# A change to a kernel

A Trainium2 kernel in raw Bass. Each change is traced through the code before it is run; then its result is given, and at the end why.

## The inputs

From the reference program:

~~~python
D_MODEL = 1024
BATCH = 1
SEQ = 256
DEPTH = 2
N_MIXERS = 2
N_HEADS = 8
HEAD_DIM = D_MODEL // N_HEADS
ATTN_WIDTH = N_HEADS * HEAD_DIM
BLOCK = 256
TOPK_BLOCKS = 3
QUERY_CHUNK = 32
CONV_WIDTH = 3
D_FF = int(math.ceil((8 * D_MODEL / 3) / 256) * 256)
N_ATTN_LAYERS = (DEPTH + 1) // 2
N_CONV_LAYERS = DEPTH // 2
EPS = 1e-6
N_A_LAYERS = DEPTH // 2
N_B_LAYERS = DEPTH - N_A_LAYERS
MIX_W = D_MODEL
MEM_LEN = 256
MEM_HEADS = 4
MEM_HEAD_DIM = 64
MEM_W = MEM_HEADS * MEM_HEAD_DIM
SEQ_MIX_W = MIX_W - MEM_W
HGRN_EXPAND = 128
HGRN_HEADS = SEQ_MIX_W // HGRN_EXPAND
HGRN_DK = HGRN_EXPAND
HGRN_DV = SEQ_MIX_W // HGRN_HEADS
HGRN_CHUNK = 64
SB_HEAD_DIM = 64
SB_HEADS = SEQ_MIX_W // SB_HEAD_DIM
SB_BLOCK = 128
A_IN_W = 4 * SEQ_MIX_W + MEM_W
B_IN_W = SEQ_MIX_W + MEM_W
N_GROUPS = 4
EXPERTS_PER_GROUP = 4
N_EXPERTS = N_GROUPS * EXPERTS_PER_GROUP
TOP_K_IN_GROUP = 2
D_EXPERT = 256
DEEPNORM_ALPHA = (2 * DEPTH) ** 0.25
DEEPNORM_BETA = (8 * DEPTH) ** -0.25
def setup_inputs(seed=0):
    out = dict(first_inputs(seed))
    for name, value in second_inputs(seed + 1).items():
        if name != "x":
            out[name + "_2"] = value
    return out
def setup_inputs(seed=0):
    import zlib
    import numpy as np
    out = dict(_drawn_inputs(seed))
    spreads = {}
    factors = {'norm_mix': 3.464,
     'norm_ffn': 4.515,
     'q_gain': 8.0,
     'k_gain': 8.0,
     'mem_2': 3.461,
     'a_gnorm_2': 8.0,
     'w_mem_kv_2': 2.999,
     'b_group_2': 8.0,
     'b_router_2': 8.0}
    for name, (base, spread) in spreads.items():
        noise = np.random.default_rng([zlib.crc32(name.encode()), seed]).standard_normal(out[name].shape)
        drawn = base * np.exp(spread * noise) if base else spread * noise
        out[name] = __import__('jax').numpy.asarray(drawn.astype(out[name].dtype))
    for name, factor in factors.items():
        out[name] = (out[name] * factor).astype(out[name].dtype)
    return out
~~~

## The kernel

This version passes the check below. Parts that the changes do not touch are left out, as marked.

~~~python
from contextlib import ExitStack, contextmanager
import concourse.bass as bass
from concourse import mybir
F32 = mybir.dt.float32
F32R = mybir.dt.float32r
U8 = mybir.dt.uint8
I32 = mybir.dt.int32
ALU = mybir.AluOpType
ACT = mybir.ActivationFunctionType
AX = mybir.AxisListType
P = 128
S = 256
TT = S // P
D = 1024
KT = D // P
NC = 512
UK = 4
RAW = 6
SPL = 3
DEPTH = 2
HEADS = 8
FF = 2816
FW = 256
NFF = FF // FW
NEXP = 16
GRP = 4
NTILE = NEXP + GRP
MIX = 768
HG = MIX // P
# ... lines 30 to 33 left out
class Count:
    def __init__(self, sem):
        self.sem, self.n, self.per, self.it = sem, 0, 0, None
    def value(self, ahead=0):
        return self.n + ahead if self.it is None else self.it * self.per + (self.n + ahead)
    def up(self, by=1):
        self.n += by
        return self.value()
# ... lines 42 to 67 left out
PLAN = stream_plan()
# ... lines 69 to 71 left out
def build(nc, A, out):
    ctx = ExitStack()
    with ctx:
        def sb(name, shape, dt=F32):
            return ctx.enter_context(nc.sbuf_tensor(name, shape, dt))
        def sem(name):
            return ctx.enter_context(nc.semaphore(name))
        raw = [sb(f"raw{i}", [P, UK, NC]) for i in range(RAW)]
        wh = [sb(f"w_high{i}", [P, UK, NC], F32R) for i in range(SPL)]
        wl = [sb(f"w_low{i}", [P, UK, NC], F32R) for i in range(SPL)]
        xs = sb("x_rows", [P, TT, D])
# ... lines 83 to 88 stand in the diff
        ah = sb("act_high", [P, 2, S], F32R)
        al = sb("act_low", [P, 2, S], F32R)
        ident = sb("ident", [P, P])
        ones = sb("ones", [P, P])
# ... lines 93 to 128 left out
        sel_turned = tv[:, :, :].rearrange("p t d -> p (t d)")[:, 0:1280].rearrange("p (w t s) -> p w t s", w=GRP + 1, t=TT)
# ... lines 130 to 132 left out
        ps = ctx.enter_context(nc.psum_tensor("ps", [P, 8, 512], F32))
        raw_loaded = [sem(f"raw_loaded{i}") for i in range(RAW)]
        cols_loaded = sem("cols_loaded")
        small_loaded = sem("small_loaded")
        masks_loaded = sem("masks_loaded")
        x_loaded = sem("x_loaded")
        ada_first = [sem(f"ada_first{i}") for i in range(6)]
# ... lines 140 to 145 stand in the diff
        act_step = sem("act_step")
        dve_step = sem("dve_step")
        ada_used = sem("ada_used")
        ada_acc = sem("ada_acc")
        sc_ready = sem("sc_ready")
        mod_sums = sem("mod_sums")
        mod_taken = sem("mod_taken")
# ... lines 153 to 157 left out
        xt_ready = sem("xt_ready")
# ... lines 159 to 161 left out
        lin_evac = sem("lin_evac")
# ... lines 163 to 166 left out
        x_ready = sem("x_ready")
# ... lines 168 to 247 left out
        def mem_wave(l, w):
# ... lines 249 to 256 left out
            return dict(heads=heads, w=4 * P, spans=((0, S), (S, 2 * S)),
                        turns=((0, 0), (P, 2 * P), (2 * P, P), (3 * P, 3 * P)), blk=HG + w, nb=1, rows=64,
# ... lines 259 to 303 left out
        def _(sp):
# ... lines 305 to 337 left out
            def gate_up(wg, wu, c0, j):
                g, u = (w.rearrange("(k p) n -> p k n", p=P) for w in (wg, wu))
                for q, k in enumerate((0, UK)):
                    load(g[:, k:k + UK, c0], u[:, k:k + UK, c0],
                         lambda r: r[:, :, 0:FW], lambda r: r[:, :, FW:2 * FW], j + q)
            def down(wd, c0, j):
                d = wd[c0, :].rearrange("(k p) (h n) -> p k h n", p=P, h=2)
                load(d[:, 0, :, :], d[:, 1, :, :], lambda r: r[:, 0:2, :], lambda r: r[:, 2:4, :], j)
            def ffn(chunks, gu, dn):
                gu(0, 0)
                n[0] += 2
                loops, rest = divmod(chunks - 1, 2)
                with looped(sp, loops, {hsp: 6, lsp: 6}) as it:
                    for r in range(2):
                        gu(it * 2 + (r + 1), 3 * r)
                        dn(it * 2 + r, 3 * r + 2)
                n[0] += 6 * loops
                for c in range(2 * loops + 1, chunks):
                    gu(c, 0)
                    dn(c - 1, 2)
                    n[0] += 3
                dn(chunks - 1, 0)
                n[0] += 1
# ... lines 361 to 364 left out
            def moe(layer):
# ... lines 366 to 376 left out
                loops = (NEXP - 1) // 2
# ... lines 378 to 428 left out
            for t in range(TT):
                sp.wait_ge(x_ready, xrd.up())
                sp.dma_start(out.rearrange("b (t p) d -> p (b t) d", p=P)[:, t, :], xs[:, t, :]).then_inc(out_done, 16)
            sp.wait_ge(out_done, 32)
        @block.gpsimd
        def _(pool):
            used = Count(ada_used)
            def ada(layer, c0, c1):
                v = A["w_ada"][layer].rearrange("(k p) n -> p k n", p=P)
                def chunk(c):
                    for q in range(2):
                        pool.wait_ge(ada_used, used.up())
                        pool.dma_start(cring[:, q, :, :], v[:, q * UK:(q + 1) * UK, bass.ds(c * NC, NC)]) \
                            .then_inc(ada_loaded[q], 16)
                if layer == c0 == 0:
                    used.n = 5
                    chunk(4)
                    gate_rows(0)
                    c0 = 5
                with looped(pool, c1 - c0, {used: 2}) as it:
                    chunk(it + c0)
            def gate_rows(layer):
                for g, c0 in enumerate((2 * D, 5 * D)):
                    pool.dma_start(gb[:, g, :], A["b_ada"][layer:layer + 1, c0:c0 + D].to_broadcast([P, D])) \
                        .then_inc(row_loaded, 16)
            xrd = Count(x_ready)
            ada(0, 0, 12)
            ada(1, 0, 8)
# ... lines 457 to 462 stand in the diff
                pool.dma_start(lnv[:, 0, :], A[f"ln_{kind}_g_2"][layer:layer + 1, :].to_broadcast([P, D])) \
                    .then_inc(row_loaded, 16)
                pool.dma_start(lnv[:, 1, :], A[f"ln_{kind}_b_2"][layer:layer + 1, :].to_broadcast([P, D])) \
                    .then_inc(row_loaded, 16)
            def router_rows(layer):
                pool.dma_start(rw[:, :, 0:4], A["w_group_2"][layer].rearrange("(k p) n -> p k n", p=P)) \
                    .then_inc(row_loaded, 16)
                pool.dma_start(rw[:, :, 4:20], A["w_router_2"][layer].rearrange("(k p) n -> p k n", p=P)) \
                    .then_inc(row_loaded, 16)
                pool.dma_start(rbias[:, 0:4], A["b_group_2"][layer:layer + 1, :].to_broadcast([P, 4])) \
# ... lines 473 to 479 stand in the diff
            for dst, src in ((mstrict, "k_strict"), (nstrict, "k_nstrict"), (nones, "k_nones")):
                pool.dma_start(dst, A[src]).then_inc(row_loaded, 16)
# ... lines 482 to 488 stand in the diff
                for t in range(TT):
                    pool.tensor_tensor(xs[:, t, :], xs[:, t, :], lnv[:, 0, :], ALU.mult).then_inc(pool_step, 1)
                    pool.wait_ge(pool_step, pst.up())
                    pool.tensor_tensor(xs[:, t, :], xs[:, t, :], lnv[:, 1, :], ALU.add).then_inc(ln_applied if t else pool_step, 1)
# ... lines 493 to 495 left out
            ln_rows("ffn", 0)
# ... lines 497 to 502 left out
        def _(act):
# ... lines 504 to 508 left out
            def split(j=0, waited=False):
# ... lines 510 to 515 left out
                if u >= SPL and not waited:
                    act.wait_ge(unit_used, used.up())
                act.activation(wh[u % SPL][:, :, 0:w], raw[u % RAW][:, :, 0:w], ACT.Copy).then_inc(h_split, 1)
                hsp.up()
            def ahead(upto):
                while n[0] < upto + SPL:
                    split()
                    n[0] += 1
            xt, v, hhr = Count(xt_ready), Count(v_ready), Count(hh_ready)
            rtr, xrd, x0r = Count(root_ready), Count(x_ready), Count(x0_ready)
            evac = Count(lin_evac)
# ... lines 527 to 540 left out
            def ln_rest(scale0=True):
                if scale0:
                    act.wait_ge(stat_ready, stat.up())
                    act.activation(xs[:, 0, :], xs[:, 0, :], ACT.Identity, bias=st[:, 6:7], scale=st[:, 4:5]).then_inc(scaled0, 1)
# ... lines 545 to 548 left out
            def rms_stats(first=False):
                root_table()
                for t in range(TT):
                    if not first:
                        act.wait_ge(x_ready if t else x0_ready, (xrd if t else x0r).up())
                    act.activation(tv[:, t, :], xs[:, t, :], ACT.Square, accum_out=st[:, t:t + 1]).then_inc(act_step, 1)
# ... lines 555 to 558 left out
            def transposed_mod(scale, shift, taken):
                if taken:
                    act.wait_ge(mod_taken, taken)
                for g in range(0, 4, 2):
                    act.wait_ge(xt_ready, xt.up(2))
# ... lines 564 to 568 left out
                    for j in (g, g + 1):
                        act.activation(hh[:, 2 * j:2 * j + 2, :], bank_k(j), ACT.Copy).then_inc(hh_ready, 1)
                        hhr.up()
            def transposed():
                for g in range(4):
                    act.wait_ge(xt_ready, xt.up())
                    act.activation(hh[:, 2 * g:2 * g + 2, :], bank_k(g), ACT.Copy).then_inc(hh_ready, 1)
                    hhr.up()
# ... lines 577 to 587 left out
            def pair(b=0, e=2):
                return ps[:, 2 * (lin[0] % 2) + b:2 * (lin[0] % 2) + e, :]
            def chunk_ready(ph, c):
                ahead(PLAN[ph] + 2 * c + 1)
                act.wait_ge(unit_used, PLAN[ph] + 2 * c + 2)
# ... lines 593 to 605 left out
            def head_out(src, dst):
                act.wait_ge(o_ready, orr.up())
                act.activation(dst, src, ACT.Copy).then_inc(oh_ready, 1)
# ... lines 609 to 622 left out
            def heads(waves, banks, begun=0, between=None, after_exps=None):
                def turn_out(w):
# ... lines 625 to 627 left out
                    act.activation(turned(w, waves[w])[:, :, 0:c], ps[:, o:o + 2, 0:c], ACT.Copy).then_inc(pt_evac, 1)
# ... lines 629 to 641 left out
            for c in range(6):
# ... lines 643 to 646 left out
                if c < 4:
                    act.activation(FT[:, 4 * c:4 * c + 4, :].rearrange("p k t -> p (k t)"),
                                                  pair().rearrange("p a b -> p (a b)"), ACT.Copy).then_inc(act_step, 1)
# ... lines 650 to 652 left out
                    act.activation(sq, pair().rearrange("p a b -> p (a b)"), ACT.Square).then_inc(lin_evac, 1)
                    act.wait_ge(lin_evac, evac.up())
                else:
                    if c == 4:
                        qk_rs()
                    act.activation(tv[:, :, (c - 4) * NC:(c - 3) * NC], pair(), ACT.Copy).then_inc(lin_evac, 1)
                    act.wait_ge(lin_evac, evac.up())
# ... lines 660 to 663 left out
            def wo(ph):
                ahead(PLAN[ph] + 1)
                ahead(PLAN[ph] + 4)
            def norm_first(which, taken):
                rms_stats()
                transposed_mod(*mod(which), taken)
# ... lines 670 to 676 stand in the diff
                    silr.up()
                def high():
                    act.wait_ge(at_ready, atr.up())
                    act.activation(ah[:, :, :], ps[:, 2, :].rearrange("p (k t) -> p k t", k=2), ACT.Copy).then_inc(ah_ready, 1)
                    ahr.up()
                def chunk(j):
                    high()
                    split(j)
                    silu()
                    split(j + 1, True)
                    split(j + 2)
                ahead(PLAN[ph])
                assert n[0] == PLAN[ph] + SPL
                split()
# ... lines 691 to 702 stand in the diff
            ffn("ffn0", NFF)
            ahead(PLAN["win"])
            norm_first(0, 5)
            ptk = Count(lin_taken)
            for c in range(6):
                chunk_ready("win", c)
                if c < 2:
                    i = act.activation(FT[:, 4 * c:4 * c + 4, :].rearrange("p k t -> p (k t)"),
                                       pair().rearrange("p a b -> p (a b)"), ACT.Copy)
                else:
                    i = act.activation(Z[:, 0:1024] if c % 2 == 0 else Z[:, 1024:2048],
                                       pair().rearrange("p a b -> p (a b)"), ACT.Copy)
                i.then_inc(lin_evac, 1)
                act.wait_ge(lin_evac, evac.up())
                lin[0] += 1
                if c in (2, 3, 4, 5):
                    act.wait_ge(lin_taken, ptk.up())
            ahead(PLAN["wout"])
            for g in range(2):
                act.activation(hh[:, 4 * g:4 * g + 4, :], Z[:, 1024 * g:1024 * g + 1024].rearrange("p (k t) -> p k t", k=4), ACT.Copy).then_inc(hh_ready, 1)
# ... lines 723 to 733 stand in the diff
                act.activation(mv[:, l, :, :].rearrange("p b m -> p (b m)"), pair(1, 2).rearrange("p a b -> p (a b)"), ACT.Copy).then_inc(lin_evac, 1)
# ... lines 735 to 741 stand in the diff
                act.wait_ge(lin_evac if last else act_step, (evac if last else step).up())
            def rows(c0, w):
                act.activation(tv[:, :, c0:c0 + w], pair()[:, :, 0:w], ACT.Copy).then_inc(lin_evac, 1)
                act.wait_ge(lin_evac, evac.up())
# ... lines 746 to 787 left out
            def router_high(rows_need):
                act.wait_ge(row_loaded, rows_need)
                act.activation(rwh, rw, ACT.Copy).then_inc(rw_high, 1)
# ... lines 791 to 803 left out
            def outs_high(a):
                act.wait_ge(v_ready, v.up())
                act.activation(two_heads(hh, a), two_heads(sfx, a), ACT.Copy).then_inc(hh_ready, 1)
# ... lines 807 to 823 left out
            act.wait_ge(x_ready, xrd.up())
# ... lines 825 to 829 left out
            def moe(ph, scale, shift):
                def sort_in():
                    act.wait_ge(router_sums, rsum.up())
                    act.activation(rows_h, x_parts, ACT.Copy).then_inc(rows_high, 1)
# ... lines 834 to 846 left out
                def window_in(w, ks=slice(0, KT)):
                    if w >= 2:
                        act.wait_ge(scattered, sct.up())
                    act.activation(window_h(hh, w)[:, ks, :], in_windows[:, w, ks, :], ACT.Copy).then_inc(window_high, 1)
# ... lines 851 to 855 left out
                def high():
                    act.wait_ge(at_ready, atr.up())
                    act.activation(ah[:, :, 0:P], ps[:, 1, 0:S].rearrange("p (k s) -> p k s", k=2), ACT.Copy).then_inc(ah_ready, 1)
                    ahr.up()
                def turns_out():
                    act.wait_ge(sel_turns, stn.up())
                    act.activation(sel_turned[:, 0:4, :, :].rearrange("p w t s -> p (w t s)"),
                                   ps[:, 6:8, :].rearrange("p a c -> p (a c)"), ACT.Copy).then_inc(act_step, 1)
                    act.wait_ge(act_step, step.up())
                    act.activation(sel_turned[:, 4, :, :].rearrange("p t s -> p (t s)"), ps[:, 5, 0:S], ACT.Copy).then_inc(turns_taken, 1)
                    act.wait_ge(turns_taken, ttk.up())
                def over_in():
                    act.wait_ge(over_gathered, ovg.up())
                    act.activation(in_windows[:, GRP, :, :].rearrange("p k s -> p (k s)"),
                                   ps[:, 4:6, :].rearrange("p a c -> p (a c)"), ACT.Copy).then_inc(over_taken, 1)
                    act.wait_ge(over_taken, ovt.up())
                def turn_in(w):
                    act.activation(turn_r(w), sel_turned[:, w, :, :], ACT.Copy).then_inc(turn_high, 1)
                    thi.up()
                def y_part(h):
                    act.activation(window_h(hh, GRP)[:, 4 * h:4 * h + 4, :], ps[:, 2 + h, :].rearrange("p (k s) -> p k s", s=P),
                                   ACT.Copy).then_inc(y_high, 1)
# ... lines 878 to 984 left out
        def _(dve):
# ... lines 986 to 999 left out
            def ahead(upto):
                while n[0] < upto + SPL:
                    split()
                    n[0] += 1
# ... lines 1004 to 1043 left out
            msum, mtk = Count(mod_sums), Count(mod_taken)
# ... lines 1045 to 1075 left out
            def transposed_mod(scale, shift):
                for g in range(0, 4, 2):
                    dve.wait_ge(xt_ready, xt.up())
# ... lines 1079 to 1087 left out
            def transposed_plain():
                for g in range(4):
                    low(g)
                xt.n += 4
# ... lines 1092 to 1121 left out
            def head_low(src, h, dst):
                dve.wait_ge(oh_ready, ohr.up())
                dve.tensor_tensor(dst, src, h.bitcast(F32), ALU.subtract).then_inc(ol_ready, 1)
# ... lines 1125 to 1195 left out
            def add_gated(g, after):
                dve.wait_ge(row0_ready, r0r.up())
                for t in range(TT):
# ... lines 1199 to 1201 left out
                    dve.tensor_tensor(tv[:, t, :].rearrange("p (a n) -> p a n", a=2), y,
                                         gb[:, g, :].rearrange("p (a n) -> p a n", a=2), ALU.mult).then_inc(dve_step, 1)
                    dve.wait_ge(dve_step, step.up())
                    dve.tensor_tensor(xs[:, t, :], xs[:, t, :], tv[:, t, :], ALU.add).then_inc(x_ready if t else x0_ready, 1)
                    dve.wait_ge(x_ready if t else x0_ready, (xrd if t else x0r).up())
                ahead(PLAN[after] - 1)
            ahead(PLAN["wo0"] + 1)
            ahead(PLAN["wo0"] + 2)
            add_gated(0, "ffn0")
            mod_cols(0, 1, 3)
# ... lines 1212 to 1217 stand in the diff
                    for t in range(TT):
                        sil = Z[:, t * FW:(t + 1) * FW]
                        up = ps[:, t, FW:2 * FW]
                        dve.scalar_tensor_tensor(
                            Z[:, 512 + t * FW:512 + (t + 1) * FW], sil, weight(t, c), up, ALU.mult, ALU.mult).then_inc(act_ready, 1)
                        acr.up()
                def low_part():
                    dve.wait_ge(ah_ready, ahr.up())
                    dve.tensor_tensor(al[:, :, :], ps[:, 2, :].rearrange("p (k t) -> p k t", k=2),
                                                 ah[:, :, :].bitcast(F32), ALU.subtract).then_inc(a_split, 1)
                    asp.up()
                def chunk(c, j, between=None):
                    low_part()
                    if between:
                        between()
                    split(j)
                    split(j + 1)
                    product(c)
                    split(j + 2)
                ahead(PLAN[ph])
                split()
                product(0)
                split(1)
                n[0] += 2
# ... lines 1242 to 1251 stand in the diff
                with looped(dve, loops - peeled, per) as it:
                    for r in range(2):
                        chunk(it * 2 + (r + 1 + 2 * peeled), 3 * r, extra and (lambda: extra(r, it)))
                n[0] += 6 * (loops - peeled)
                for q in range(chunks - 1 - 2 * loops):
                    chunk(2 * loops + 1 + q, 0)
                    n[0] += 3
                low_part()
            def ada_in_loop(r, it):
                ada(0, 10 + r, ft_acc[:, bass.ds(it * 2 + r, 1), :].rearrange("p a n -> p (a n)"), it)
            ffn("ffn0", NFF, lambda t, c: 1.0, ada_in_loop)
# ... lines 1263 to 1267 left out
            evac, ptk = Count(lin_evac), Count(lin_taken)
# ... lines 1269 to 1271 left out
            for c in range(6):
# ... lines 1273 to 1280 left out
                dve.wait_ge(lin_evac, evac.up())
# ... lines 1282 to 1298 left out
            for g in range(2):
                dve.wait_ge(hh_ready, hhr.up())
                dve.tensor_tensor(hl[:, 4 * g:4 * g + 4, :], Z[:, 1024 * g:1024 * g + 1024].rearrange("p (k t) -> p k t", k=4),
                                            hh[:, 4 * g:4 * g + 4, :].bitcast(F32), ALU.subtract).then_inc(h_ready, 1)
                hr.up()
            wo("wout")
            add_gated(0, "ffn1")
            rms_apply()
            transposed_mod(*mod(1))
# ... lines 1308 to 1318 stand in the diff
            q, f, kk, g = FT[:, 0:6, :], FT[:, 6:12, :], FT[:, 6:12, :], FT[:, 12:18, :]
            for c in range(7):
                ahead(PLAN["a_in"] + 2 * c + 1)
                if c == 3:
                    dve.wait_ge(lin_evac, 17)
# ... lines 1324 to 1327 left out
                if c == 4:
                    dve.wait_ge(exp_ready, exr.up())
                    dve.scalar_tensor_tensor(pfx, f, 0.0, kd, ALU.min, ALU.subtract).then_inc(dve_step, 1)
# ... lines 1331 to 1362 left out
            for l in range(9):
                m = 2 ** max(l - 1, 0)
                for u in range(2):
                    hs = half_heads(u)
                    dve.wait_ge(lev_scores, levs.up())
                    if 1 <= l < 8:
                        qb, ka, nb = halves(qd[:, hs, :], m)[:, :, 1, :], halves(kk[:, hs, :], m)[:, :, 0, :], 3 * S // (2 * m)
                        dve.tensor_tensor(qb, qb, pair_decay(m, hs, 0).to_broadcast([P, nb, m]), ALU.mult).then_inc(dve_step, 1)
                        dve.wait_ge(dve_step, step.up())
                        dve.tensor_tensor(ka, ka, pair_decay(m, hs, 1).to_broadcast([P, nb, m]), ALU.mult).then_inc(dk_ready, 1)
# ... lines 1373 to 1385 left out
            def outs_low(a):
                dve.wait_ge(hh_ready, hhr.up())
                dve.tensor_tensor(two_heads(hl, a), two_heads(sfx, a), two_heads(hh, a).bitcast(F32), ALU.subtract).then_inc(ol_ready, 1)
# ... lines 1389 to 1397 left out
            def post_norm(after, last=False):
# ... lines 1399 to 1401 left out
                for t in range(TT):
# ... lines 1403 to 1415 left out
                    for a in range(2):
                        dve.bn_stats(st[:, 32 + 12 * t + 6 * a:38 + 12 * t + 6 * a], xs[:, t, a * 512:(a + 1) * 512]).then_inc(dve_step, 1)
# ... lines 1418 to 1420 left out
                if last:
                    dve.wait_ge(row_loaded, 368)
                    for t in range(TT):
                        x = xs[:, t, :]
                        dve.scalar_tensor_tensor(x, x, st[:, 56 + 2 * t:57 + 2 * t], lnv[:, 0, :], ALU.subtract, ALU.mult).then_inc(dve_step, 1)
# ... lines 1426 to 1429 left out
                        dve.scalar_tensor_tensor(x, x, st[:, 4 + t:5 + t], lnv[:, 1, :], ALU.mult, ALU.add).then_inc(x_ready, 1)
                        dve.wait_ge(x_ready, xrd.up())
# ... lines 1432 to 1435 left out
                dve.tensor_scalar(xs[:, 1, :], xs[:, 1, :], st[:, 58:59], st[:, 5:6], ALU.subtract, ALU.mult).then_inc(x_ready, 1)
                dve.wait_ge(x_ready, xrd.up())
# ... lines 1438 to 1441 left out
            def router_low():
                dve.wait_ge(rw_high, rwc.up())
                dve.tensor_tensor(rwl, rw, rwh.bitcast(F32), ALU.subtract).then_inc(rw_low, 1)
# ... lines 1445 to 1550 left out
            def moe(ph):
                def window_in(w, ks=slice(0, KT)):
                    dve.wait_ge(window_high, whi.up())
                    dve.tensor_tensor(window_h(hl, w)[:, ks, :], in_windows[:, w, ks, :], window_h(hh, w)[:, ks, :].bitcast(F32),
                                      ALU.subtract).then_inc(window_ready, 1)
# ... lines 1556 to 1561 left out
                def low_part():
                    dve.wait_ge(ah_ready, ahr.up())
                    dve.tensor_tensor(al[:, :, 0:P], ps[:, 1, 0:S].rearrange("p (k s) -> p k s", k=2),
                                      ah[:, :, 0:P].bitcast(F32), ALU.subtract).then_inc(a_split, 1)
                    asp.up()
                def y_out(w):
                    dve.wait_ge(y_high, yhi.up())
                    dve.tensor_tensor(window_h(hl, w), ps[:, 2:4, :].rearrange("p a (k s) -> p (a k) s", s=P),
                                      window_h(hh, w).bitcast(F32), ALU.subtract).then_inc(y_low, 1)
# ... lines 1571 to 1596 left out
                for h in range(2):
                    dve.wait_ge(y_high, yhi.up())
                    dve.tensor_tensor(window_h(hl, GRP)[:, 4 * h:4 * h + 4, :], ps[:, 2 + h, :].rearrange("p (k s) -> p k s", s=P),
                                      window_h(hh, GRP)[:, 4 * h:4 * h + 4, :].bitcast(F32), ALU.subtract).then_inc(y_low, 1)
# ... lines 1601 to 1615 left out
            def sb_soft(w):
                nb = sb_buf(w)
                diagonal = nb.rearrange("p a (c t) -> p a c t", c=3)[:, :, 0:3:2, :]
                dve.wait_ge(l_ready, lr.up())
                dve.scalar_tensor_tensor(nb, sb_scores(w), 0.0, nb, ALU.max, ALU.add).then_inc(dve_step, 1)
# ... lines 1621 to 1647 left out
        def _(pe):
            lsp, used = Count(l_split), Count(unit_used)
            n = [0]
            def mm3(o, h1, l1, h2, l2, start, stop):
                pe.matmul(o, h1, h2, start=start, stop=False, skip_group_check=True)
                pe.matmul(o, h1, l2, start=False, stop=False, skip_group_check=True)
                return pe.matmul(o, l1, h2, start=False, stop=stop, skip_group_check=True)
            def unit_rows(u, bank, k0, w, first, last, rows0=False, fresh=()):
                pe.wait_ge(l_split, lsp.up())
                for t in range(TT):
                    for k in range(UK):
                        tok = slice(t * P, (t + 1) * P)
                        if t == 0 and k in fresh:
                            pe.wait_ge(ol_ready, olr.up())
                        i = mm3(bank(t)[:, 0:w], hh[:, k0 + k, tok], hl[:, k0 + k, tok],
                                wh[u % SPL][:, k, 0:w], wl[u % SPL][:, k, 0:w],
                                first and k == 0, last and k == UK - 1)
                    if rows0 and t == 0:
                        i.then_inc(row0_ready, 1)
                        r0r.up()
                i.then_inc(unit_used, 1)
                used.up()
# ... lines 1670 to 1683 stand in the diff
            lin = [0]
            def chunk(kind, w=NC, fresh=False, between=None):
                if lin[0] >= 2:
                    pe.wait_ge(lin_evac, evac.up())
                pair = 2 * (lin[0] % 2)
                for q in range(2):
                    if kind == "rows":
                        unit_rows(n[0], lambda t: ps[:, pair + t, :], UK * q, w, q == 0, q == 1)
                    else:
                        pe.wait_ge(l_split, lsp.up())
                        unit_features(n[0], pair, w // P, UK * q, q == 0, q == 1, fresh).then_inc(unit_used, 1)
                        used.up()
                    n[0] += 1
                    if between and q == 0:
                        between()
                lin[0] += 1
# ... lines 1700 to 1708 left out
            def transposes(src):
                for g in range(4):
                    for k in range(2):
                        for t in range(TT):
                            c = (2 * g + k) * P
                            i = pe.transpose(ps[:, 4 + g, k * S + t * P:k * S + (t + 1) * P], src[:, t, c:c + P], ident[:, :])
                    i.then_inc(xt_ready, 1)
                    xt.up()
            usedd, msum, mtk = Count(ada_used), Count(mod_sums), Count(mod_taken)
            ft_acc = FT[:, :, :].rearrange("p (c a) t -> p c (a t)", a=2)
            def keep_busy(count, bank):
                for _ in range(count):
                    pe.matmul(ps[:, bank, 0:P], ones[:, :], ident[:, :], start=True, stop=True)
# ... lines 1722 to 1766 left out
            pe.wait_ge(mod_taken, mtk.up())
# ... lines 1768 to 1787 left out
            def heads(waves, banks, begun=0, after_scores=None):
                def turn(w):
                    pe.wait_ge(p_ready, pr.up())
                    if w:
                        pe.wait_ge(pt_evac, pte.value(1))
                    for a in range(2):
                        for x, y in waves[w]["turns"]:
                            i = pe.transpose(ps[:, banks["turned"] + a, y:y + P], prob(w)[:, a, x:x + P], ident[:, :])
                    i.then_inc(pt_ready, 1)
                    ptr.up()
# ... lines 1798 to 1824 left out
            for c in range(6):
                chunk("features" if c < 4 else "rows", fresh=c == 0, between=second_scores if c == 5 else None)
                if 1 <= c <= 4:
                    pe.wait_ge(lin_evac, c)
# ... lines 1829 to 1834 left out
                if c == 4:
                    pe.wait_ge(mod_taken, mtk.up())
# ... lines 1837 to 1839 left out
            pe.wait_ge(lin_evac, 6)
# ... lines 1841 to 1844 left out
            keep_busy(8, 0)
            pe.wait_ge(ada_used, usedd.up(8))
            mod_cols(0, 1, 3)
            keep_busy(8, 0)
            pe.wait_ge(xn_ready, xn.up())
# ... lines 1850 to 1856 stand in the diff
                        u = n[0] + j + q
                        for t in range(TT):
                            for k in range(UK):
                                bank_of_h(fresh and t == 0, k)
                                tok = slice(t * P, (t + 1) * P)
                                i = mm3(ps[:, t, :], hh[:, UK * q + k, tok], hl[:, UK * q + k, tok],
                                        wh[u % SPL][:, k, :], wl[u % SPL][:, k, :], q == 0 and k == 0, q == 1 and k == UK - 1)
                        i.then_inc(unit_used, 1)
                        used.up()
                def turn():
                    pe.wait_ge(act_ready, acr.up(2))
                    for k in range(2):
                        for t in range(TT):
                            i = pe.transpose(ps[:, 2, k * S + t * P:k * S + (t + 1) * P],
                                             Z[:, 512 + t * FW + k * P:512 + t * FW + (k + 1) * P], ident[:, :])
                    i.then_inc(at_ready, 1)
                    atr.up()
                def down(j, first, last):
                    pe.wait_ge(a_split, asp.up())
                    pe.wait_ge(l_split, lsp.up())
                    u = n[0] + j
                    for t in range(TT):
                        for k in range(2):
                            tok = slice(t * P, (t + 1) * P)
                            for h in range(2):
                                i = mm3(ps[:, 4 + 2 * t + h, :], ah[:, k, tok], al[:, k, tok],
                                        wh[u % SPL][:, 2 * k + h, :], wl[u % SPL][:, 2 * k + h, :],
                                        first and k == 0, last and k == 1)
                        if last and t == 0:
                            i.then_inc(row0_ready, 1)
                            r0r.up()
                    i.then_inc(unit_used, 1)
                    used.up()
                gate_up(0, fresh)
                n[0] += 2
                turn()
                gate_up(0)
                down(2, True, False)
                n[0] += 3
                turn()
# ... lines 1897 to 1903 stand in the diff
                        gate_up(3 * r)
                        down(3 * r + 2, False, False)
                n[0] += 6 * loops
                for _ in range(rest):
                    turn()
                    gate_up(0)
                    down(2, False, False)
                    n[0] += 3
                turn()
                if before_last:
                    before_last()
                down(0, False, True)
                n[0] += 1
            def ffn_gate(layer):
                pe.wait_ge(ada_used, usedd.up(4))
                mod_gate(layer, 1, 0)
# ... lines 1920 to 1926 left out
            pe.wait_ge(mod_taken, mtk.up(2))
            for c in range(6):
# ... lines 1929 to 1934 left out
                chunk("features", fresh=c == 0)
            pe.wait_ge(mod_taken, mtk.up(2))
            keep_busy(34, 6)
            pe.wait_ge(h_ready, hr.up(2))
            out_rows()
# ... lines 1940 to 1969 stand in the diff
            pe.wait_ge(lin_evac, lin[0])
            heads(MEM[0], LATE_BANKS)
            pe.wait_ge(ol_ready, olr.up(2))
            dqr, exr = Count(dk_ready), Count(exp_ready)
            q, kk = FT[:, 0:6, :], FT[:, 6:12, :]
            levs, levt = Count(lev_scores), Count(lev_taken)
            for l in range(9):
                for u in range(2):
# ... lines 1978 to 1982 left out
                    for j in range(3):
                        h = 3 * u + j
                        if l < 8:
                            for t in range(TT):
                                tok = slice(t * P, (t + 1) * P)
# ... lines 1988 to 2018 left out
            def after_norm(count, fill):
                keep_busy(fill, 0)
                for t in range(TT):
                    if t:
                        pe.wait_ge(x_ready, count)
                    else:
                        pe.wait_ge(scaled0, sc0.up())
                    for g in range(4):
# ... lines 2027 to 2029 left out
                        if t:
                            i.then_inc(xt_ready, 1)
                            xt.up()
            def router():
                keep_busy(8, 0)
                pe.wait_ge(rw_low, rwlr.up())
                for t in range(TT):
                    tok = slice(t * P, (t + 1) * P)
# ... lines 2038 to 2049 left out
            def moe(applied):
# ... lines 2051 to 2108 left out
                def gate_up(c):
                    w = c // GRP
                    for q in range(2):
                        if c % GRP == 0 and (q == 0 or c == 0):
                            pe.wait_ge(window_ready, wrd.up())
                        if c == 0 and q:
                            gate_in()
                        pe.wait_ge(l_split, lsp.up())
                        u = n[0]
                        for k in range(UK):
                            i = mm3(ps[:, 0, :], window_h(hh, w)[:, UK * q + k, :], window_h(hl, w)[:, UK * q + k, :],
                                    wh[u % SPL][:, k, :], wl[u % SPL][:, k, :], q == 0 and k == 0, q == 1 and k == UK - 1)
                        i.then_inc(unit_used, 1)
                        used.up()
                        n[0] += 1
                def turn():
                    pe.wait_ge(act_ready, acr.up())
                    for k in range(2):
                        i = pe.transpose(ps[:, 1, k * P:(k + 1) * P], Z[:, 512 + k * P:512 + (k + 1) * P], ident[:, :])
                    i.then_inc(at_ready, 1)
                    atr.up()
                def down(c):
                    first, last = c % GRP == 0, c % GRP == GRP - 1
                    pe.wait_ge(a_split, asp.up())
                    pe.wait_ge(l_split, lsp.up())
                    if first and c:
                        pe.wait_ge(y_low, ylo.up())
                    u = n[0]
                    final = c == NTILE - 1
                    for a in range(2):
                        for b in range(2):
                            k, h = (b, a) if final else (a, b)
                            i = mm3(ps[:, 2 + h, :], ah[:, k, 0:P], al[:, k, 0:P], wh[u % SPL][:, 2 * k + h, :], wl[u % SPL][:, 2 * k + h, :],
                                    first and k == 0, last and k == 1)
                        if final and a == 0:
                            i.then_inc(y_half, 1)
                    i.then_inc(unit_used, 1)
                    used.up()
                    n[0] += 1
# ... lines 2148 to 2202 left out
            def sb_rest(w):
                pe.wait_ge(sp_ready, spr.up())
                for a in range(2):
                    bank, nb = sb_scores(w)[:, a, :], sb_buf(w)[:, a, :]
# ... lines 2207 to 2211 left out
            def sb_outs(w):
# ... lines 2213 to 2215 left out
                for a in range(2):
                    h, nb = 2 * w + a, sb_buf(w)[:, a, :]
# ... lines 2218 to 2240 left out
def kernel(**inputs):
# ... lines 2242 to 2267 left out
    A = {name: nc.dram_tensor(f"in_{name}", a.shape, _mybir.dt.from_np(a.dtype), kind="ExternalInput").ap()
# ... lines 2269 to 2273 left out
~~~

## The check

Each version is built for the chip and then run in the instruction-level simulator with its race detector on. The run must end, and the outputs must be finite and agree with the reference within bounds. A version can fail by a data race, a semaphore race, a deadlock, NaN or inf, wrong values, a read of memory that it has not written, or a refusal by the build. The simulator fills memory that was never written with NaN and refuses most reads of bytes that still belong to an earlier tile. The race detector takes semaphore waits and drains, with what follows from them, as order. Queue order serves between TensorE's matmuls and transposes, except in the row-tile case below; on another engine it does not order a compute instruction's write after an earlier compute instruction's read, whatever the distance. It also counts as data races, when nothing orders them, two engines on one PSUM bank and 32-partition quadrant, reads included; two matmuls from different row tiles of one tiling mode into one bank and quadrant; and two Pool instructions in which different Q7 cores both read or both write the same 16 partitions, the cores being counted from each operand's start partition. A wait on an engine's compute instruction covers its earlier compute instructions. Most reads of SBUF or PSUM bytes last written under another tensor's name are refused, padding included.

## Change 1, to the kernel above

~~~diff
--- before.py
+++ after.py
@@ -83,6 +83,9 @@
         hh = sb("h_high", [P, KT, S], F32R)
         hl = sb("h_low", [P, KT, S], F32R)
         FT = sb("features", [P, 20, S])
+        features_at = nc.sbuf_base - 20 * S * 4
+        mem_h, mem_l = (nc.alloc_sbuf_tensor_at(name, [P, KT, S], F32R, offset=features_at + i * KT * S * 4)
+                        for i, name in enumerate(("mem_t_high", "mem_t_low")))
         tv = sb("rows", [P, TT, D])
         W = sb("scratch", [P, 41 * 256])
         Z = sb("small", [P, 8 * 256])
@@ -140,6 +143,9 @@
         ada_loaded = [sem(f"ada_loaded{i}") for i in range(2)]
         row_loaded = sem("row_loaded")
         mem_loaded = sem("mem_loaded")
+        mem_turned = sem("mem_turned")
+        mem_high = sem("mem_high")
+        mem_low = sem("mem_low")
         h_split = sem("h_split")
         l_split = sem("l_split")
         unit_used = sem("unit_used")
@@ -457,6 +463,8 @@
             pool.wait_ge(x_ready, xrd.up(2))
             gate_rows(1)
             ada(1, 8, 12)
+            pool.wait_ge(xt_ready, 16)
+            pool.dma_start(tv[:, :, :], A["mem_2"].rearrange("b (t p) d -> p (b t) d", p=P)).then_inc(mem_loaded, 16)
             pool.wait_ge(x_ready, xrd.up(2))
             olr = Count(ol_ready)
             def ln_rows(kind, layer):
@@ -473,7 +481,6 @@
                     .then_inc(row_loaded, 16)
                 pool.dma_start(rbias[:, 4:20], A["b_router_2"][layer:layer + 1, :].to_broadcast([P, 16])) \
                     .then_inc(row_loaded, 16)
-            pool.dma_start(tv[:, :, :], A["mem_2"].rearrange("b (t p) d -> p (b t) d", p=P)).then_inc(mem_loaded, 16)
             pool.wait_ge(ol_ready, olr.up(len(MOBA) + len(MEM[0]) + 3))
             ln_rows("mix", 0)
             router_rows(0)
@@ -482,7 +489,7 @@
             pst, lnd = Count(pool_step), Count(ln_applied)
             def apply_rows(turns):
                 pool.wait_ge(x_ready, xrd.up())
-                pool.wait_ge(xt_ready, 4 * turns)
+                pool.wait_ge(xt_ready, 4 * turns - 4)
                 if turns != 8:
                     pool.wait_ge(window_ready, 2 if turns == 7 else GRP + 4)
                 pool.wait_ge(row_loaded, ROWS[turns])
@@ -670,7 +677,11 @@
             wo("wo0")
             norm_first(1, 3)
             silr, atr, ahr = Count(sil_ready), Count(at_ready), Count(ah_ready)
-            def ffn(ph, chunks):
+            mtn = Count(mem_turned)
+            def mem_part(g):
+                act.wait_ge(mem_turned, mtn.up())
+                act.activation(mem_h[:, 2 * g:2 * g + 2, :], ps[:, 3, :].rearrange("p (k t) -> p k t", k=2), ACT.Copy).then_inc(mem_high, 1)
+            def ffn(ph, chunks, with_mem=False):
                 def silu():
                     act.wait_ge(unit_used, used.up())
                     act.activation(Z[:, 0:512].rearrange("p (t n) -> p t n", t=2), ps[:, 0:2, 0:FW], ACT.Silu).then_inc(sil_ready, 1)
@@ -691,12 +702,18 @@
                 silu()
                 split(1, True)
                 n[0] += 2
-                loops = (chunks - 1) // 2
+                peeled = 6 if with_mem else 0
+                for c in range(1, 1 + peeled):
+                    chunk(0)
+                    n[0] += 3
+                    if c >= 3:
+                        mem_part(c - 3)
+                loops = (chunks - 1 - peeled) // 2
                 with looped(act, loops, {hsp: 6, used: 6, silr: 2, atr: 2, ahr: 2}):
                     chunk(0)
                     chunk(3)
                 n[0] += 6 * loops
-                for _ in range(chunks - 1 - 2 * loops):
+                for _ in range(chunks - 1 - peeled - 2 * loops):
                     chunk(0)
                     n[0] += 3
                 high()
@@ -723,11 +740,12 @@
                 hhr.up()
             wo("wout")
             norm_first(1, 7)
-            ffn("ffn1", NFF)
+            ffn("ffn1", NFF, True)
             ahead(PLAN["mem"])
             act.wait_ge(x_ready, xrd.up())
-            transposed()
             for l in range(DEPTH):
+                if l:
+                    transposed()
                 chunk_ready("mem", l)
                 act.activation(mk[:, l, :, :].rearrange("p b m -> p (b m)"), pair(0, 1).rearrange("p a b -> p (a b)"), ACT.Copy).then_inc(act_step, 1)
                 act.wait_ge(act_step, step.up())
@@ -735,7 +753,6 @@
                 act.wait_ge(lin_evac, evac.up())
                 lin[0] += 1
             ahead(PLAN["a_in"])
-            transposed()
             def features(b0, nb, func, last=True, skip=0, scale=1.0):
                 src = pair().rearrange("p a (b t) -> p (a b) t", t=S)[:, skip:skip + nb, :]
                 act.activation(FT[:, b0:b0 + nb, :], src, func, scale=scale).then_inc(lin_evac if last else act_step, 1)
@@ -1212,6 +1229,11 @@
             rms_apply()
             transposed_mod(*mod(1))
             silr, acr, ahr, asp = Count(sil_ready), Count(act_ready), Count(ah_ready), Count(a_split)
+            mhi = Count(mem_high)
+            def mem_rest(g):
+                dve.wait_ge(mem_high, mhi.up())
+                dve.tensor_tensor(mem_l[:, 2 * g:2 * g + 2, :], ps[:, 3, :].rearrange("p (k t) -> p k t", k=2),
+                                  mem_h[:, 2 * g:2 * g + 2, :].bitcast(F32), ALU.subtract).then_inc(mem_low, 1)
             def ffn(ph, chunks, weight, extra=None, first_extra=None):
                 def product(c, r=0):
                     dve.wait_ge(sil_ready, silr.up())
@@ -1242,10 +1264,12 @@
                 loops = (chunks - 1) // 2
                 peeled = 0
                 if first_extra:
-                    for r in range(2):
-                        chunk(1 + r, 0, lambda: first_extra(r))
+                    for r in range(6):
+                        chunk(1 + r, 0, (lambda: first_extra(r)) if r < 2 else None)
                         n[0] += 3
-                    peeled = 1
+                        if r >= 2:
+                            mem_rest(r - 2)
+                    peeled = 3
                 per = {hsp: 6, lsp: 6, silr: 2, acr: 4, ahr: 2, asp: 2}
                 if extra:
                     per.update({accd: 12, usedd: 4})
@@ -1308,11 +1332,10 @@
             ffn("ffn1", NFF, lambda t, c: 1.0, first_extra=lambda r: ada(1, 10 + r, acc_of(1, 10 + r)))
             mod_gate(1, 0)
             add_gated(1, "mem")
+            ahead(PLAN["mem"] + 1)
             transposed_plain()
-            for l in range(DEPTH):
-                ahead(PLAN["mem"] + 2 * l + 1)
+            ahead(PLAN["mem"] + 3)
             ahead(PLAN["a_in"])
-            transposed_plain()
             exr, dkr, dqr = Count(exp_ready), Count(qk_in), Count(dk_ready)
             upd = Count(sums_ready)
             levs, levt = Count(lev_scores), Count(lev_taken)
@@ -1670,14 +1693,14 @@
             def bank_of_h(fresh, k):
                 if fresh and k % 2 == 0:
                     pe.wait_ge(h_ready, hr.up())
-            def unit_features(u, b0, nb, k0, first, last, fresh=False):
+            def unit_features(u, b0, nb, k0, first, last, fresh=False, x=(hh, hl)):
                 for b in range(nb):
                     o = ps[:, b0 + b // 2, (b % 2) * S:(b % 2 + 1) * S]
                     for k in range(UK):
                         bank_of_h(fresh and b == 0, k)
                         c0 = 0
                         cs = slice(c0 + b * P, c0 + (b + 1) * P)
-                        i = mm3(o, wh[u % SPL][:, k, cs], wl[u % SPL][:, k, cs], hh[:, k0 + k, :], hl[:, k0 + k, :],
+                        i = mm3(o, wh[u % SPL][:, k, cs], wl[u % SPL][:, k, cs], x[0][:, k0 + k, :], x[1][:, k0 + k, :],
                                 first and k == 0 and b % 2 == 0, last and k == UK - 1)
                 return i
             evac, r0r = Count(lin_evac), Count(row0_ready)
@@ -1850,7 +1873,18 @@
             transposes(tv)
             pe.wait_ge(mod_taken, mtk.up())
             acr, atr, asp = Count(act_ready), Count(at_ready), Count(a_split)
-            def ffn(ph, chunks, fresh=True, before_last=None):
+            mlo = Count(mem_low)
+            def mem_turn(g):
+                if g:
+                    pe.wait_ge(mem_low, mlo.up())
+                else:
+                    pe.wait_ge(mem_loaded, 16)
+                for k in range(2):
+                    for t in range(TT):
+                        c = (2 * g + k) * P
+                        i = pe.transpose(ps[:, 3, k * S + t * P:k * S + (t + 1) * P], tv[:, t, c:c + P], ident[:, :])
+                i.then_inc(mem_turned, 1)
+            def ffn(ph, chunks, fresh=True, before_last=None, with_mem=False):
                 def gate_up(j, fresh=False):
                     for q in range(2):
                         pe.wait_ge(l_split, lsp.up())
@@ -1897,7 +1931,14 @@
                 gate_up(0)
                 down(2, False, False)
                 n[0] += 3
-                loops, rest = divmod(chunks - 3, 2)
+                peeled = 4 if with_mem else 0
+                for g in range(peeled):
+                    turn()
+                    gate_up(0)
+                    mem_turn(g)
+                    down(2, False, False)
+                    n[0] += 3
+                loops, rest = divmod(chunks - 3 - peeled, 2)
                 with looped(pe, loops, {lsp: 6, used: 6, acr: 4, atr: 2, asp: 2}):
                     for r in range(2):
                         turn()
@@ -1940,30 +1981,29 @@
             keep_busy(26, 0)
             pe.wait_ge(xn_ready, xn.up())
             transposes(tv)
-            ffn("ffn1", NFF, before_last=lambda: ffn_gate(1))
-            keep_busy(32, 2)
-            pe.wait_ge(x_ready, 4)
-            pe.wait_ge(mem_loaded, 16)
-            transposes(tv)
+            ffn("ffn1", NFF, before_last=lambda: ffn_gate(1), with_mem=True)
+            pe.wait_ge(mod_taken, mtk.up())
+            pe.wait_ge(mem_low, mlo.up())
             for l in range(DEPTH):
-                if True:
-                    pe.wait_ge(lin_evac, evac.up())
+                if l:
+                    pe.wait_ge(x_ready, 4)
+                    transposes(xs)
+                pe.wait_ge(lin_evac, evac.up())
                 pair = 2 * (lin[0] % 2)
                 for q in range(2):
                     pe.wait_ge(l_split, lsp.up())
-                    unit_features(n[0], pair, 2, UK * q, q == 0, q == 1, l == 0)
+                    unit_features(n[0], pair, 2, UK * q, q == 0, q == 1, x=(mem_h, mem_l))
                     for t in range(TT):
                         for k in range(UK):
                             tok = slice(t * P, (t + 1) * P)
                             u = n[0]
-                            i = mm3(ps[:, pair + 1, t * S:(t + 1) * S], hh[:, UK * q + k, tok], hl[:, UK * q + k, tok],
+                            i = mm3(ps[:, pair + 1, t * S:(t + 1) * S], mem_h[:, UK * q + k, tok], mem_l[:, UK * q + k, tok],
                                     wh[u % SPL][:, k, 256:512], wl[u % SPL][:, k, 256:512],
                                     q == 0 and k == 0 and t == 0, q == 1 and k == UK - 1)
                     i.then_inc(unit_used, 1)
                     used.up()
                     n[0] += 1
                 lin[0] += 1
-            transposes(xs)
             for c, (kind, w) in enumerate((("features", 512), ("features", 512), ("features", 512), ("rows", 512),
                                            ("rows", 256), ("features", 512), ("features", 512))):
                 chunk(kind, w, c == 0)
~~~

### Trace

1. The hunks in order.
- Allocation: `mem_h`, `mem_l`, each [128, 8, 256] F32R (8192 B per partition), placed over `FT` (20480 B).
- Semaphores: `mem_turned`, `mem_high`, `mem_low`.
- Pool: the mem DMA into `tv` moves up behind `xt_ready` 16. `apply_rows` waits for `4 * turns - 4`.
- ACT: `mem_part` reads bank 3 and writes `mem_h`. ffn1 peels 6 chunks. One `transposed()` stays, at l = 1.
- DVE: `mem_rest` reads bank 3 and writes `mem_l`. Six chunks are peeled. One `transposed_plain()` stays.
- PE: `unit_features` takes `x`. `mem_turn` writes bank 3. ffn1 peels 4 iterations. The mem projections read `mem_h` and `mem_l`, and `transposes(xs)` sits at l = 1.

2. Address. `features_at = nc.sbuf_base - 20 * S * 4` directly follows the allocation of `FT`, whose size is 20·256·4 = 20480 B, a multiple of 32. If the base is the running top, `mem_h` lies over FT blocks 0-7 and `mem_l` over 8-15, ending at 16384 of 20480. Both stay inside. How the builder moves its base is not printed; no other printed line contradicts this reading.

3. Trip counts in ffn1, with NFF = 11. PE does chunks 0, 1 and 2 before the peel, then g = 0..3 is chunks 3..6, and `divmod(11 - 3 - 4, 2)` is (2, 0), giving 7..10. ACT runs c = 1..6, then (10 - 6)//2 = 2 trips, giving 7..10. DVE runs r = 0..5 as chunks 1..6, sets `peeled = 3`, and runs 5 - 3 = 2 trips from chunk it·2 + r + 7, giving 7..10. Each peeled chunk advances by 3 units, so 18 units are a multiple of both SPL and RAW. SP keeps its own loop with the same unit order. The counts agree.

4. Bank 3 handshake. First trip (chunk 3): PE does turn, gate_up, `mem_turn(0)` after `mem_loaded` 16, then down. ACT at c = 3 waits `mem_turned` 1 and writes `mem_h[:, 0:2]`, with `mem_high` 1. DVE at r = 2 waits `mem_high` 1, reads bank 3 and raises `mem_low` 1. `mem_turn(1)` waits `mem_low` 1 before it rewrites the bank. Middle trip g = 2 waits 2. Last trip g = 3 waits 3, and `pe.wait_ge(mem_low, mlo.up())` after ffn waits 4. No two engines hold bank 3 together. The ffn itself uses banks 0-1, 2 and 4-7.

5. Can this hang? ACT's mem_part(0) follows its whole chunk 3, whose last split needs PE's down. PE issues mem_turn(0) before that down and needs only the DMA there. DVE's mem_rest(0) follows split(j+2), which needs the same down. PE at chunk 4 waits `mem_low` 1 after its gate_up; the `l_split` values for that gate_up come from earlier DVE splits, and DVE reaches mem_rest(0) without needing anything from chunk 4. No cycle appears.

6. The mem DMA on Pool. It follows `ada(1, 8, 12)`, whose last load waits for `ada_used` from DVE's first extras (chunks 1 and 2). PE needs the data only in chunk 3, and chunks 1-2 do not need it, so nothing circles. `xt_ready` gains 4 per `transposes`: layer 0 mix and ffn reach 8, layer 1 mix 12, ffn 16. At 16 PE has finished its reads of the normed `tv`, and `xn_ready` ordered the DVE write before them. Does DVE's `add_gated(1, "mem")` overwrite `tv` while PE transposes it? DVE has passed `mem_high` 4, which ACT raised after `mem_turned` 4. That chain orders it.

7. Former contents of FT. Earlier layer 1 reads of features by DVE and PE precede DVE's `rms_apply`, PE's transposes and hence `mem_turned` 1. ACT writes only after that, and DVE writes `mem_l` after `mem_high`. The remaining suspicion is `acc_of(1, 10 + r)`: layer 0's loop keeps accumulators in `ft_acc`, a view of FT. Indices 0..9 there hold layer 0's chunks 10, 11 and layer 1's 0..7. If chunks 10 and 11 of layer 1 lay in FT blocks 0-15, `mem_part` or `mem_rest` would overwrite them before `mod_gate(1, 1, 0)` reads. The body of `acc_of` is left out, so nothing is claimed; this stays a risk.

8. `mod_taken` on PE. The printed waits are 1, 1, 1, 2, 2 and now 1 more. The sum is 8. ACT's thresholds 3, 5 and 7 for the norms put the last gate at 8. So the added wait is met by DVE's `mod_gate(1, 0)`, before DVE needs anything of the mem phase. It also frees the gate's bank before the l = 0 matmuls write banks 0 and 1. lin[0] is 12 there, pair 0; l = 1 takes banks 2 and 3, free since `a_split` and `mem_low` 4.

9. Mem phase order. PE at l = 0 uses units m, m+1. DVE's `ahead(PLAN["mem"] + 1)` splits up to m+3, which needs unit m used; PE gives that without `h_ready`, since `fresh` is gone. ACT's `chunk_ready("mem", 0)` splits up to m+3, waits for m and m+1, evacuates, then enters `transposed()`. PE waits `x_ready` 4 and transposes `xs` into banks 4-7, whose down sums DVE has read by then. ACT fills `hh`, DVE `hl`, and both meanwhile have m+2 and m+3 split, so PE can proceed. DVE's `ahead(PLAN["mem"] + 3)` then needs m+2 used. All progress.

10. Counters. `h_ready` loses 4 increments and PE loses the 4 waits of mem's `fresh`; a_in's `chunk(kind, w, c == 0)` takes the remaining 4. ACT and DVE both drop 4 of `xt` and `hh_ready`. Pool's literal becomes 4·7 - 4 = 24: 16, plus 4 for xs, plus 4 of `after_norm`. That matches. `lin_evac` totals are unchanged, so the literal 17 holds.

11. Overwrites of `hh`, `hl` and the alias. ACT's write to `hh` at l = 1 follows `unit_used` of mem units, hence all ffn1 reads. ACT's later FT features follow `unit_used` of a_in, after PE's last read of `mem_h`. FT is rewritten under its own name by `features` before q, f and g are read; blocks 16-19 are not aliased.

12. Operands. ACT and DVE read PSUM and write 4-byte SBUF; DVE has one PSUM input. `mem_h` as F32R mirrors `hh`, with the `bitcast(F32)` in the subtraction. PE reads all eight k blocks of both, each written by g = 0..3.

13. Weighing. No printed line yields a fault. The riskiest new access is the `mem_h` write over FT; its reads are closed by `pe.wait_ge(mem_low, mlo.up())` at 4, and its earlier owners by `mem_turned`. The unseen `acc_of` is the main doubt, with the base address behind it. The forecast is a pass.

Verdict before the run: it passes the check (chance of passing: 80 in 100).

### Result

The version passed the check. It also gave the right result on a Trainium2 chip.

## Why change 1 passed

A near version deadlocked:

~~~text
DeadlockException: Deadlock detected!
simulate(): machine quiescent with 20 timeline(s) still parked — deadlock:
  core 0 I-1232: parked on SemWait { wait: SyncWait { sync_type: semaphore, id: 138, ant_name: Some("xt_ready"), wait_mode: sem_ge_imm, wait_value: Some(28), wait_reg: None }, receive_overhead_ns: 8 }
  core 0 I-2130: parked on SemWait { wait: SyncWait { sync_type: semaphore, id: 192, ant_name: Some("over_gathered"), wait_mode: sem_ge_imm, wait_value: Some(1), wait_reg: None }, receive_overhead_ns: 8 }
[cut]
~~~

From that version to this one:

~~~diff
--- before.py
+++ after.py
@@ -490,5 +490,5 @@
             def apply_rows(turns):
                 pool.wait_ge(x_ready, xrd.up())
-                pool.wait_ge(xt_ready, 4 * turns)
+                pool.wait_ge(xt_ready, 4 * turns - 4)
                 if turns != 8:
                     pool.wait_ge(window_ready, 2 if turns == 7 else GRP + 4)
~~~

The change removes one `transposes(tv)` from PE. Its replacement, `mem_turn`, counts on `mem_turned`, so `xt_ready` loses 4 increments. Pool's `apply_rows` waits for that semaphore by a literal and is the place most easily missed.

In the new version `xt_ready` reaches 16 after ffn1's transposes. It gains 4 from `transposes(xs)` and 4 from `after_norm`, which increments only under `if t:`. The total is 24, and `pool.wait_ge(xt_ready, 4 * turns - 4)` asks for 24 at turns 7.

The near version kept `4 * turns`. Its message shows I-1232 parked on `xt_ready` 28, which is 4 · 7, a count that no printed PE instruction reaches at that point. It also shows I-2130 parked on `over_gathered` 1, the wait in ACT's `over_in`. That is likely downstream, since the rows Pool should apply never come; the cut list does not show the link.

The rule comes from the code's own counts: a literal threshold must follow the increments that remain. The move onto `FT` is kept right separately, by the chain `mem_turned`, `mem_high`, `mem_low` and PE's last `mlo.up()`.

The trace in hindsight. The forecast was right. Step 10 decided it: it recounted 16 + 4 + 4 = 24 against `4 * turns - 4`, which is where the near version hung.

Step 6 is false in "DVE's first extras (chunks 1 and 2)". `cring` holds one chunk in two halves, so the last load, chunk 11, can wait only for the use of chunk 10, which is the extra in ffn chunk 1. The extra in chunk 2 uses chunk 11 itself. The conclusion stands.

Step 2 rested on the builder's unseen base, and step 7 left `acc_of` open because its body is not printed. The passing run and the right chip result settle both for this version. Step 10's call with turns 7 is also in left-out lines; the message's 28 supports it.

To carry over. When a change moves work from a shared semaphore to a new one, recount every literal threshold on the old semaphore, on every engine, including queues whose own work did not change.
